# A change to a kernel

A Trainium2 kernel in raw Bass. Each change is traced through the code before it is run; then its result is given, and at the end why.

## The inputs

From the reference program:

~~~python
D_MODEL = 1024
BATCH = 1
SEQ = 256
DEPTH = 2
DEC_BATCH = 8
DEC_SEQ = 1
PAST_LEN = 256
PAGE_SIZE = 128
N_HEADS = 16
HEAD_DIM = D_MODEL // N_HEADS
MOBA_BLOCK = 256
MOBA_TOPK = 3
QUERY_CHUNK = 64
CONV_WIDTH = 31
D_FF = 2816
N_EXPERTS = 8
MOE_TOPK = 2
D_FF_EXPERT = 3584
EXPERT_GROUP = 128
N_ATTN_LAYERS = (DEPTH + 1) // 2
N_CONV_LAYERS = DEPTH // 2
LN_EPS = 1e-5
DEEPNORM_ALPHA = (2 * DEPTH) ** 0.25
DEEPNORM_BETA = (8 * DEPTH) ** -0.25
kernel_name = 'moba_conformer_moe_decoder_step'
~~~

The reference program's inputs, by name, type and shape:

~~~text
x_prompt: float32 [1, 256, 1024]
x_sample: float32 [8, 1, 1024]
cache_k: float32 [1, 20, 128, 16, 64]
cache_v: float32 [1, 20, 128, 16, 64]
state_conv: float32 [1, 8, 30, 1024]
page_table: int32 [8, 2]
c_prompt: float32 [1, 1024]
c_sample: float32 [8, 1024]
ada_w: float32 [2, 1024, 6144]
ada_b: float32 [2, 6144]
ln_g: float32 [2, 2, 1024]
ln_b: float32 [2, 2, 1024]
attn_w_qkv: float32 [1, 1024, 3072]
attn_w_o: float32 [1, 1024, 1024]
conv_w_pw1: float32 [1, 1024, 2048]
conv_b_pw1: float32 [1, 2048]
conv_w_dw: float32 [1, 31, 1024]
conv_b_dw: float32 [1, 1024]
conv_ln_g: float32 [1, 1024]
conv_ln_b: float32 [1, 1024]
conv_w_pw2: float32 [1, 1024, 1024]
conv_b_pw2: float32 [1, 1024]
ffn_w1: float32 [1, 1024, 2816]
ffn_w3: float32 [1, 1024, 2816]
ffn_w2: float32 [1, 2816, 1024]
moe_w_router: float32 [1, 1024, 8]
moe_b_router: float32 [1, 8]
moe_w1: float32 [1, 8, 1024, 3584]
moe_w3: float32 [1, 8, 1024, 3584]
moe_w2: float32 [1, 8, 3584, 1024]
~~~

## The kernel

This version passes the check below. Parts that the changes do not touch are left out, as marked.

~~~python
from contextlib import ExitStack
import concourse.bass as bass
from concourse import mybir
F32 = mybir.dt.float32
F32R = mybir.dt.float32r
I32 = mybir.dt.int32
U32 = mybir.dt.uint32
ALU = mybir.AluOpType
ACT = mybir.ActivationFunctionType
AX = mybir.AxisListType
P = 128
D = 1024
KC = D // P
TP = 256
NS = 8
T = TP + NS
# ... lines 17 to 23 left out
NE = 8
FE = 3584
SMALL = 64
COLUMNS = 3 * NE
MAX_SMALL = NE
# ... lines 29 to 32 left out
ALPHA = float(4.0 ** 0.25)
# ... lines 34 to 44 left out
PRM_LNG, PRM_LNB, PRM_PW1, PRM_BDW, PRM_CLG, PRM_CLB, PRM_PW2, PRM_DW = 96, 128, 160, 176, 184, 192, 200, 256
CHUNKS = ((0, 2), (2, 2), (4, 2), (6, 1))
NCH = len(CHUNKS)
WBUF = 3
# ... lines 49 to 61 left out
TURN_AT = [n + 2 for n in LAST_W3]
TURN_HALVES = {n + b: (p, b) for p, n in enumerate(TURN_AT[:-1]) for b in range(2)}
# ... lines 64 to 69 stand in the diff
          conv_b_dw, conv_ln_g, conv_ln_b, conv_w_pw2, conv_b_pw2, ffn_w1, ffn_w3, ffn_w2,
          moe_w_router, moe_b_router, moe_w1, moe_w3, moe_w2,
          y_prompt, y_sample, nk_prompt, nv_prompt, nk_sample, nv_sample, nc_prompt, nc_sample):
    ctx = ExitStack()
    with ctx:
# ... lines 75 to 77 left out
        def ev(name):
            if name not in sems:
                sems[name] = ctx.enter_context(nc.semaphore(name))
            return sems[name]
        ring = sb("ring", [P, RING, SLOTW])
        xT = sb("xT", [P, KC, T])
        hT = sb("hT", [P, KC, T])
        h_hi = sb("h_hi", [P, KC, T], F32R)
        h_lo = sb("h_lo", [P, KC, T], F32R)
        w_hi_all = sb("w_hi", [P, WBUF * SLOTW + KC * NS], F32R)
        w_lo_all = sb("w_lo", [P, WBUF * SLOTW + KC * NS], F32R)
# ... lines 89 to 91 left out
        zT = sb("zT", [P, KC, T])
        prm = sb("prm", [P, 512])
        adaT = sb("adaT", [P, 2, 48, 9])
        ident = sb("ident", [P, P])
        ones = sb("ones", [P, P])
        mean_w = sb("mean_w", [P, P])
        before = sb("before", [P, P])
        iota_slot = sb("iota_slot", [P, P])
        iota_e = sb("iota_e", [P, NE])
# ... lines 101 to 104 left out
        std = sb("std", [P, T])
        warm = sb("warm", [P, 1])
        rstd = sb("rstd", [P, T])
        t8 = sb("t8", [P, KC, NS])
        fuse_a = sb("fuse_a", [P, KC, 9])
        fuse_b = sb("fuse_b", [P, KC, 9])
        wr = sb("wr", [P, KC, NE])
# ... lines 112 to 166 left out
        sq = arena[:, 0:KC * T].rearrange("p (c t) -> p c t", t=T)
# ... lines 168 to 203 left out
        dif = sb("dif", [P, 3], at=moe)
        edif = sb("edif", [P, 3], at=moe)
        gts = sb("gts", [P, 3, 2], at=moe)
        oh = sb("oh", [P, 2, 3, NE], at=moe)
        sel = sb("sel", [P, 3, NE], at=moe)
        rank_w = sb("rank_w", [P, 3, COLUMNS + 1], at=moe)
        gate_w = sb("gate_w", [P, 3, COLUMNS + 1], at=moe)
# ... lines 211 to 349 left out
        class Steps:
            def __init__(self, eng, sem):
                self.eng, self.sem, self.n, self.open = eng, sem, {}, {}
            def __call__(self, ins, sem=None, by=1):
                sem = self.sem if sem is None else sem
# ... lines 355 to 358 left out
            def add(self, sem, by):
                self.settle()
                self.eng.sem_inc(sem, by)
# ... lines 362 to 364 left out
            def settle(self):
                for key, sem in self.open.items():
                    self.eng.wait_ge(sem, self.n[key])
                self.open = {}
            def announce(self, name):
                self.settle()
                self.eng.sem_inc(ev(name), 1)
        @block_.tensor
        def _(pe):
            def group(name):
                n = len(order)
                if n >= NBANK:
                    pe.wait_ge(psum_drained, n - NBANK + 1)
                order.append(name)
                where[name] = n
                return banks[:, n % NBANK, :]
            def filled(ins):
                ins.then_inc(psum_filled, 1)
# ... lines 383 to 474 left out
            def norm(i, z, s, rest=(KC - 2, KC - 1), beside=(), between=None):
                for c in rest:
                    mean_chunk(i, z, c)
                first = 1 if between is None else 0
                for f in beside[:first]:
                    ada_rows(*f)
                if between is not None:
                    between()
                for part in range(PARTS):
                    pe.wait_ge(ev("ln_squares_ready"), PARTS * i + part + 1)
                    for c in range(KC)[part * KC // PARTS:(part + 1) * KC // PARTS]:
                        mm = pe.matmul(stat2[:, 0:T], mean_w[:, :], s[:, c, :], start=(c == 0), stop=(c == KC - 1))
                mm.then_inc(ev("stats_filled"), 1)
                for f in beside[first:3]:
                    ada_rows(*f)
# ... lines 490 to 518 left out
            def kept(name):
                pe.wait_ge(psum_drained, where[name] + 1)
# ... lines 521 to 661 left out
            def taps(c):
# ... lines 663 to 671 left out
                filled(mm)
            for j in range(4):
                if j:
                    dense([("p1", j), ("p1g", j)], h_hi, h_lo)
                else:
# ... lines 677 to 680 left out
                    for k in range(KC):
                        bk = group(("stT", k))
                        for i in range(2):
                            mm = pe.transpose(bk[:, i * 120:(i + 1) * 120], st_rows[0:120, i, k * P:(k + 1) * P], ident[0:120, 0:120])
                        filled(mm)
# ... lines 686 to 698 left out
            norm(2, ydw, sq, beside=beside_norm[2], between=turn_u)
            behind = mean_behind(3, zT)
            dense_first(("p2", 0), "p2_x", lambda k: k // 2 + 1, behind)
            ada_rows(*beside_norm[2][3])
# ... lines 703 to 716 stand in the diff
            pe.wait_ge(ev("selected_ready"), 1)
            bk = group("ranks")
            for i, (t0, tn) in enumerate(TILES):
                for b in range(i):
                    pe.matmul(bk[0:tn, 8 * i:8 * i + 8], ones[:, 0:tn], sel[:, b, :], start=(b == 0), stop=False)
                mm = pe.matmul(bk[0:tn, 8 * i:8 * i + 8], before[0:tn, 0:tn], sel[0:tn, i, :], start=(i == 0), stop=True)
            for i, (t0, tn) in enumerate(TILES):
# ... lines 724 to 730 stand in the diff
                    for h, c0 in ((h_tok_hi, SMALL), (h_tok_lo, 0)):
                        for i, (t0, tn) in enumerate(TILES):
                            mm = pe.matmul(banks[:, b, :], sel_s[0:tn, i, c0:c0 + P], h[i][0:tn, b * 512:(b + 1) * 512],
                                           start=(c0 > 0 and i == 0), stop=(c0 == 0 and i == 2))
                    mm.then_inc(ev("small_rows_filled"), 1)
            def cols_small(w):
                pe.wait_ge(ev("small_rows_kept"), w + 1)
                for k in range(KC):
                    mm = pe.transpose(banks[:, 2 + k // 4, k % 4 * P:(k % 4 + 1) * P], out_sb[:, k * P:(k + 1) * P], ident[:, :])
                mm.then_inc(ev("small_x_filled"), 1)
            def rows_large(d):
                at, _room = row_places(d)
                pe.wait_ge(ev("large_sel_ready"), 1 if d is None else d + 1)
                for n, h in enumerate((h_tok_hi, h_tok_lo)):
                    for b in range(2):
                        for i, (t0, tn) in enumerate(TILES):
                            mm = pe.matmul(at[n][:, b, :], sel_m[0:tn, i, :], h[i][0:tn, b * 512:(b + 1) * 512],
                                           start=(i == 0), stop=(i == 2))
                    mm.then_inc(ev("large_rows_filled"), 1)
            def cols_large(d):
                at, room = row_places(d)
                for n in range(2):
                    pe.wait_ge(ev("large_rows_kept"), (0 if d is None else 2 * d) + n + 1)
                    for k in range(KC):
                        mm = pe.transpose(at[n][:, k // 4, k % 4 * P:(k % 4 + 1) * P], room[n][:, k * P:(k + 1) * P], ident[:, :])
                    mm.then_inc(ev("large_x_filled"), 1)
            def y_part(w, part):
                if part == 0:
                    pe.wait_ge(ev("moe_out_kept"), w + 1)
                    pe.wait_ge(ev("moe_gs_kept"), w + 1)
                    pe.wait_ge(ev("moe_y_zeroed"), 1)
# ... lines 762 to 778 left out
            def turn_large(w, p):
# ... lines 780 to 786 left out
                if CHUNKS[p][1] == 1:
                    pe.sem_inc(ev("moe_gT_filled"), 1)
            def unit(w, n, x_passes, g_passes):
# ... lines 790 to 815 left out
                mm.then_inc(ev("moe_units_used"), 1)
# ... lines 817 to 891 left out
            last = items(pe, lambda: small(0, first=True), lambda d: small(d + 1),
# ... lines 893 to 895 left out
            norm(4, zT, hT, range(KC))
            for half in range(2):
                pe.wait_ge(ev("y_ready"), half + 1)
                for i, (t0, tn) in enumerate(TILES):
                    bk = group(("y", half, i))
                    for c in range(4):
                        mm = pe.transpose(bk[0:tn, c * P:(c + 1) * P], xT[:, 4 * half + c, t0:t0 + tn], ident[:, :])
                    filled(mm)
        @block_.scalar
        def _(act):
            def see(name):
                n = where[name]
                act.wait_ge(psum_filled, n + 1)
# ... lines 909 to 921 stand in the diff
                act.wait_ge(ev("stats_filled"), 2 * i + 2)
                act.activation(std[:, :], banks[:, 7, 0:T], ACT.Sqrt, bias=eps_t[:, 0:1]).then_inc(ev("ln_std_ready"), 1)
# ... lines 924 to 936 left out
            def operand(i):
                for half in range(2):
                    c = slice(4 * half, 4 * half + 4)
                    act.wait_ge(ev("h_part_ready"), 2 * i + half + 1)
                    act.copy(h_hi[:, c, :], hT[:, c, :]).then_inc(ev("h_hi_ready"), 1)
            def keep(name, dst, src):
                act.copy(dst, src(see(name))).then_inc(ev("act_kept"), 1)
            def ada_row(layer, j):
                keep(("ada", layer, j), arow[(layer * 12 + j) % 4], lambda bk: bk[:, :])
            def stream_operand(n, stage, beside):
                for c in range(KC):
                    act.wait_ge(ev("x_rooted"), 4 * n + c // 2 + 1)
                    act.activation(h_hi[:, c, 0:TP], hT[:, c, 0:TP], ACT.Identity, bias=fuse_b[:, c, 0:1]).then_inc(ev(stage + "_hi_ready"), 1)
                    if c == 0:
                        act.wait_ge(ev("x_samples_ready"), n + 1)
                        act.copy(h_hi[:, :, TP:T], hT[:, :, TP:T]).then_inc(ev(stage + "_hi_ready"), 1)
                for f in beside[1:3]:
                    ada_row(*f)
            def affine(n, g, b):
                act.wait_ge(ev("z_rooted"), n + 1)
                for c in range(KC):
                    act.activation(xT[:, c, :], zT[:, c, :], ACT.Identity, bias=prm[:, b + c:b + c + 1],
                                   scale=prm[:, g + c:g + c + 1]).then_inc(ev("affine_ready"), 1)
# ... lines 960 to 962 left out
            for half in range(2):
                act.wait_ge(ev("first_modulation_ready"), half + 1)
                for c in range(4 * half, 4 * half + 4):
                    act.activation(h_hi[:, c, 0:TP], xT[:, c, 0:TP], ACT.Identity, bias=adaT[:, 0, c, 0:1],
                                   scale=adaT[:, 0, KC + c, 0:1]).then_inc(ev("qkv_x_hi_ready"), 1)
                    if c % 4 == 0:
                        h = slice(4 * half, 4 * half + 4)
                        act.wait_ge(ev("first_samples_ready"), half + 1)
                        act.copy(h_hi[:, h, TP:T], hT[:, h, TP:T]).then_inc(ev("qkv_x_hi_ready"), 1)
# ... lines 972 to 974 left out
            def exps(c):
                for hh in range(2):
                    act.wait_ge(ev("scores_ready"), 2 * c + hh + 1)
                    for i, cols in enumerate((slice(0, P), slice(P, 384))):
                        k = 2 * hh + i
                        last = act.activation(P_p[:, hh, cols], S_p[:, hh, cols], ACT.Exp, bias=st_p[:, 4 + k:5 + k],
                                              scale=0.125, accum_out=st_p[:, 8 + k:9 + k])
                        last.then_inc(ev("exps_ready"), 1)
            def attend(c):
                for hh in range(2):
                    act.copy(PT_p[:, hh, :], see(("probsT", c, hh))[:, 0:384]).then_inc(ev("probsT_kept"), 1)
            def keep_attention(c):
                act.copy(attn_hi[:, c, 0:TP], see(("attn", c))[:, 0:TP]).then_inc(ev("attn_hi_ready"), 1)
# ... lines 988 to 1007 left out
            act.activation(s_self[:, 5:6], s_self[:, 0:1], ACT.Exp, bias=s_self[:, 3:4],
                           scale=0.125).then_inc(ev("sample_exps_ready"), 1)
# ... lines 1010 to 1039 left out
            def diagonals(n0, n1):
                for n in range(n0, n1):
# ... lines 1042 to 1049 left out
                    act.activation(dw_diag[:, n % DIAGS, :], ident[:, :], ACT.Copy,
                                   scale=prm[:, PRM_DW + j * KC + c:PRM_DW + j * KC + c + 1]).then_inc(ev("diag_ready"), 1)
            for m in range(KC):
# ... lines 1053 to 1055 left out
                bk = see((g, m % 2))
                act.activation(sgc[:, m % 2, :], bk[:, 0:T], ACT.Sigmoid,
                               bias=prm[:, PRM_PW1 + KC + m:PRM_PW1 + KC + m + 1]).then_inc(ev("sigmoid_ready"), 1)
# ... lines 1059 to 1067 left out
            affine(1, PRM_LNG + KC, PRM_LNB + KC)
            norm(2, ydw, sq)
            act.activation(warm[:, 0:1], eps_t[:, 0:1], ACT.Silu)
            def conv_high(p):
                act.wait_ge(ev("conv_silu_ready"), 2 * p + 2)
                act.copy(h_hi[:, 2 * p:2 * p + 2, :], hT[:, 2 * p:2 * p + 2, :]).then_inc(ev("p2_x_hi_ready"), 1)
            for p in range(4):
                act.wait_ge(ev("conv_normed"), p + 1)
                for c in (2 * p, 2 * p + 1):
                    act.activation(hT[:, c, :], ydw[:, c, :], ACT.Silu, scale=prm[:, PRM_CLG + c:PRM_CLG + c + 1],
                                   bias=prm[:, PRM_CLB + c:PRM_CLB + c + 1]).then_inc(ev("conv_silu_ready"), 1)
# ... lines 1079 to 1082 left out
                ada_row(*f)
            for j in range(4):
# ... lines 1085 to 1104 stand in the diff
            def keep_small(w):
                act.wait_ge(ev("small_x_filled"), w + 1)
                act.copy(x_s[:, :, :, :].rearrange("p k s n -> p (k s n)"), flat(h3_b)).then_inc(ev("small_x_ready"), 1)
            def keep_rows_large(d):
                at, room = row_places(d)
                for n in range(2):
                    act.wait_ge(ev("large_rows_filled"), (0 if d is None else 2 * d) + n + 1)
                    act.copy(room[n], flat(at[n])).then_inc(ev("large_rows_kept"), 1)
            def keep_large(d):
                at, _room = row_places(d)
                for n in range(2):
                    act.wait_ge(ev("large_x_filled"), (0 if d is None else 2 * d) + n + 1)
                    act.copy(x_m[:, n, :, :].rearrange("p k n -> p (k n)"), flat(at[n])).then_inc(ev("large_x_ready"), 1)
            def keep_out(w):
                act.wait_ge(ev("moe_units_used"), ES * w + WBUF + ES)
                act.copy(out_sb, flat(out_b)).then_inc(ev("moe_out_kept"), 1)
            def used(w, n):
                act.wait_ge(ev("moe_units_used"), ES * w + WBUF + n + 1)
            def small(w, first=False):
                for n in range(ES):
                    if not first or n >= WBUF:
                        cast(w, n)
                    if n == WBUF - 1 and not first:
                        keep_out(w - 1)
                    if first and n == FIRST_ROWS_AT + WBUF:
                        keep_rows_large(None)
                    if first and n == FIRST_COLS_AT + WBUF:
                        keep_large(None)
                    for p, (j, wide) in enumerate(CHUNKS):
                        if n == LAST_W1[p] + WBUF:
                            used(w, LAST_W1[p])
                            if not first or p:
                                act.wait_ge(ev("moe_gT_filled"), 2 * (NCH * w + p))
                            act.copy(h_rows[:, 0, 0:512 * wide], flat(h1_b)[:, 0:512 * wide]).then_inc(ev("moe_h1_kept"), 1)
                        if n == LAST_W3[p] + WBUF:
                            used(w, LAST_W3[p])
                            act.copy(h_rows[:, 1, 0:512 * wide], flat(h3_b)[:, 0:512 * wide]).then_inc(ev("moe_h3_kept"), 1)
                        if n == TURN_AT[p] + WBUF:
# ... lines 1143 to 1146 left out
                        if n == min(TURN_AT[p] + WBUF + 2, ES - 2):
# ... lines 1148 to 1152 left out
            def large(d, w):
                for n in range(ES):
                    cast(w, n)
                    if n == WBUF - 1:
                        keep_out(w - 1)
                    for p, (j, wide) in enumerate(CHUNKS):
                        if n == LAST_W1[p] + WBUF:
# ... lines 1160 to 1162 left out
                        if n == TURN_AT[p] + WBUF:
                            act.wait_ge(ev("moe_gT_filled"), 2 * (NCH * w + p) + 2)
                            act.copy(g_buf[:, p % 2, 0:512 * wide], flat(t_b)[:, 0:512 * wide]).then_inc(ev("moe_g_hi_ready"), 1)
# ... lines 1166 to 1173 stand in the diff
                         lambda d, n_small: large(d, n_small + d + 1))
            keep_out(last)
            norm(4, zT[:, :, :], hT[:, :, :])
            for half in range(2):
                for i, (t0, tn) in enumerate(TILES):
                    act.copy(y_rows[i][0:tn, half * 512:(half + 1) * 512], see(("y", half, i))[0:tn, :]).then_inc(ev("y_tok_ready"), 1)
        @block_.vector
        def _(dve):
            step = Steps(dve, ev("vector_step"))
            settle, announce = step.settle, step.announce
# ... lines 1184 to 1192 left out
            def ada_row(layer, j):
                bk = take(("ada", layer, j))
                drained(dve.tensor_copy(arow[(layer * 12 + j) % 4], bk[:, :]))
                announce("ada_row_kept")
                pending.append((layer, j))
            def ada_turn():
# ... lines 1199 to 1201 left out
                bias = prm[:, layer * 48 + 4 * j:layer * 48 + 4 * j + 4].unsqueeze(2).to_broadcast([P, 4, 9])
                drained(dve.scalar_tensor_tensor(adaT[:, layer, 4 * j:4 * j + 4, :], bk[:, 0:36].rearrange("p (m n) -> p m n", n=9),
                                                 plus, bias, ALU.add, ALU.add))
# ... lines 1205 to 1244 left out
            def fuse(g, b, layer, k):
                scale, shift = (adaT[:, layer, kk * KC:(kk + 1) * KC, :] for kk in (k + 1, k))
                settle()
                for out, v in ((fuse_a, g), (fuse_b, b)):
                    step(dve.tensor_tensor(out[:, :, :], scale, prm[:, v:v + KC].unsqueeze(2).to_broadcast([P, KC, 9]), ALU.mult))
                settle()
                step(dve.tensor_tensor(fuse_b[:, :, :], fuse_b[:, :, :], shift, ALU.add))
            def norm_stream(n, z, stage, behind, beside):
# ... lines 1253 to 1255 left out
                for c in range(4):
                    step(dve.tensor_scalar(hT[:, c, 0:TP], z[:, c, 0:TP], fuse_a[:, c, 0:1], None, ALU.mult))
                step(dve.tensor_tensor(t8[:, :, :], z[:, :, TP:T], fuse_a[:, :, 1:9], ALU.mult))
                root(n)
                announce("ln_done")
                step(dve.tensor_tensor(t8[:, :, :], t8[:, :, :], rstd[:, TP:T].unsqueeze(1).to_broadcast([P, KC, NS]), ALU.mult))
                for p in range(4):
# ... lines 1263 to 1265 left out
                    step(dve.tensor_tensor(hT[:, c, 0:TP], hT[:, c, 0:TP], rstd[:, 0:TP].unsqueeze(1).to_broadcast([P, 2, TP]),
                                           ALU.mult), ev("x_rooted"))
                    if p == 0:
                        settle()
                        step(dve.tensor_tensor(hT[:, :, TP:T], t8[:, :, :], fuse_b[:, :, 1:9], ALU.add), ev("x_samples_ready"))
                hi_ready, lo_ready = ev(stage + "_hi_ready"), ev(stage + "_lo_ready")
                for c in range(KC):
                    dve.wait_ge(hi_ready, norm_chunk(c))
                    step(dve.scalar_tensor_tensor(h_lo[:, c, 0:TP], hT[:, c, 0:TP], fuse_b[:, c, 0:1], h_hi[:, c, 0:TP].bitcast(F32),
                                                  ALU.add, ALU.subtract), lo_ready)
                    if c == 0:
                        step(dve.tensor_tensor(h_lo[:, :, TP:T], hT[:, :, TP:T], h_hi[:, :, TP:T].bitcast(F32), ALU.subtract), lo_ready)
                for f in beside[:3]:
                    ada_row_kept(*f)
            def z_rooted(z):
                for s in (slice(0, 4), slice(4, 8)):
                    step(dve.tensor_tensor(z[:, s, :], z[:, s, :], rstd[:, :].unsqueeze(1).to_broadcast([P, 4, T]), ALU.mult))
                announce("z_rooted")
            def ada_row_kept(layer, j):
# ... lines 1285 to 1303 stand in the diff
                settle()
            def residual_chunk(layer, k, c, src, done):
                step(dve.tensor_tensor(t8[:, c, :], src[:, TP:T], adaT[:, layer, k * KC + c, 1:9], ALU.mult))
                done(dve.scalar_tensor_tensor(zT[:, c, 0:TP], src[:, 0:TP], col(layer, k, c), zT[:, c, 0:TP], ALU.mult, ALU.add))
                settle()
                step(dve.tensor_tensor(zT[:, c, TP:T], zT[:, c, TP:T], t8[:, c, :], ALU.add), ev("ln_chunk_ready"))
            def centre(i, z):
# ... lines 1311 to 1313 left out
                for part in range(PARTS):
                    c = slice(part * KC // PARTS, (part + 1) * KC // PARTS)
                    step(dve.tensor_tensor(z[:, c, :], z[:, c, :], mean.unsqueeze(1).to_broadcast([P, KC // PARTS, T]), ALU.subtract),
                         ev("ln_centered"))
            def root(i):
                dve.wait_ge(ev("ln_std_ready"), i + 1)
                step(dve.reciprocal(rstd[:, :], std[:, :]))
# ... lines 1321 to 1324 left out
            def affine(z, g, b):
                for c in range(KC):
                    step(dve.tensor_scalar(xT[:, c, :], z[:, c, :], prm[:, g + c:g + c + 1], prm[:, b + c:b + c + 1],
                                           ALU.mult, ALU.add))
                announce("ln_done")
# ... lines 1330 to 1333 left out
            announce("cT_ready")
            for k in range(KC):
                bk = take(("xT", k))
                drained(dve.tensor_copy(xT[:, k, :], bk[:, 0:T]))
# ... lines 1338 to 1378 left out
            def kept(name):
                assert order[taken[0]] == name, (order[taken[0]], name)
                taken[0] += 1
                act_kept[0] += 1
                dve.wait_ge(ev("act_kept"), act_kept[0])
                step.add(psum_drained, 1)
# ... lines 1385 to 1449 left out
            for n in range(KC):
# ... lines 1451 to 1458 left out
                for i in PAGES_AT[n]:
                    sample_scores(i)
                    if i == NS - 1:
                        dve.sem_inc(ev("sample_scores_ready"), 1)
# ... lines 1463 to 1558 left out
            def tap(j, c):
                ins = dve.scalar_tensor_tensor(ydw[:, c, 0:TP], up[:, c, j:j + TP], w_dw(j, c), ydw[:, c, 0:TP], ALU.mult, ALU.add)
# ... lines 1561 to 1569 left out
            for j in range(4):
                pair = (2 * j, 2 * j + 1)
                ba = [take((("p1", j), m)) for m in range(2)]
                for m in range(2):
# ... lines 1574 to 1576 left out
                    bias = prm[:, PRM_PW1 + c:PRM_PW1 + c + 1]
# ... lines 1578 to 1580 left out
                dve.sem_inc(ev("u_chunk_ready"), 1)
# ... lines 1582 to 1607 left out
            announce("u_ready")
# ... lines 1609 to 1615 left out
            announce("u_tok_ready")
            root(2)
            for p in range(4):
                c = slice(2 * p, 2 * p + 2)
                step(dve.tensor_tensor(ydw[:, c, :], ydw[:, c, :], rstd[:, :].unsqueeze(1).to_broadcast([P, 2, T]), ALU.mult), ev("conv_normed"))
            announce("ln_done")
            for p in range(4):
                c = slice(2 * p, 2 * p + 2)
                dve.wait_ge(ev("p2_x_hi_ready"), p + 1)
                step(dve.tensor_tensor(h_lo[:, c, :], hT[:, c, :], h_hi[:, c, :].bitcast(F32), ALU.subtract), ev("p2_x_lo_ready"))
# ... lines 1626 to 1629 left out
            for c in range(KC):
                bk = take((("p2", c // 2), c % 2))
# ... lines 1632 to 1634 left out
                if c == 1:
                    ada_row_kept(*beside_norm[2][3])
                    while pending:
                        ada_turn()
# ... lines 1639 to 1645 stand in the diff
                dve.tensor_tensor(lo, ring[:, pos_of(n), :], hi.bitcast(F32), ALU.subtract).then_inc(ev("moe_lo_ready"), 1)
            dve.wait_ge(ev("u_stored"), 32)
            step(dve.memset(logit[:, :, :], 0.0))
# ... lines 1649 to 1654 stand in the diff
            settle()
            for i in range(3):
# ... lines 1657 to 1660 left out
            step(dve.tensor_tensor(dif[:, :], top[:, :, 1], top[:, :, 0], ALU.subtract))
            announce("top_ready")
            step(dve.tensor_copy(topf[:, :, :], topi[:, :, 0:2]))
            settle()
            for k in range(2):
                for i in range(3):
                    step(dve.tensor_scalar(oh[:, k, i, :], iota_e[:, :], topf[:, i, k:k + 1], None, ALU.is_equal))
# ... lines 1668 to 1689 stand in the diff
                    cols = slice(half * 512, (half + 1) * 512)
                    dve.wait_ge(ev("h_tok_hi_ready"), 2 * i + half + 1)
                    drained(dve.tensor_tensor(h_tok_lo[i][0:tn, cols], bk[0:tn, :], h_tok_hi[i][0:tn, cols].bitcast(F32), ALU.subtract))
            bk = take("ranks")
            for i, (t0, tn) in enumerate(TILES):
                step(dve.scalar_tensor_tensor(rank_w[0:tn, i, 0:NE], bk[0:tn, 8 * i:8 * i + 8], 1.0, sel[0:tn, i, :],
                                              ALU.add, ALU.mult))
            settle()
            for i, (t0, tn) in enumerate(TILES):
                step(dve.tensor_scalar(rank_w[0:tn, i, 0:NE], rank_w[0:tn, i, 0:NE], -1.0, None, ALU.add))
# ... lines 1700 to 1703 left out
            dve.wait_ge(small_step, 1)
            dve.wait_ge(ev("moe_constants_ready"), 1)
# ... lines 1706 to 1715 stand in the diff
            for i, least in enumerate((0, SMALL, P, P + SMALL, 2 * P)):
                step(dve.tensor_scalar(over[:, i, :], cnt[:, :], float(least), None, ALU.is_gt))
            settle()
            step(dve.tensor_tensor(listed[:, 0:NE], over[:, 0, :], over[:, 1, :], ALU.subtract))
            step(dve.tensor_tensor(base_s[:, :], over[:, 1, :], over[:, 3, :], ALU.add))
            step(dve.tensor_copy(listed[:, NE:2 * NE], over[:, 1, :]))
            step(dve.tensor_copy(listed[:, 2 * NE:3 * NE], over[:, 3, :]))
            step(dve.tensor_scalar(rank_w[:, :, 2 * NE:3 * NE], rank_w[:, :, 0:NE], float(-P), None, ALU.add))
            step(dve.tensor_copy(rank_w[:, :, NE:2 * NE], rank_w[:, :, 0:NE]))
            settle()
            step(dve.tensor_tensor(listed[:, 0:NE], listed[:, 0:NE], over[:, 2, :], ALU.add))
            step(dve.tensor_scalar(base_s[:, :], base_s[:, :], float(P), None, ALU.mult))
            settle()
            step(dve.tensor_tensor(listed[:, 0:NE], listed[:, 0:NE], over[:, 3, :], ALU.subtract))
            step(dve.tensor_tensor(rank_w[:, :, 0:NE], rank_w[:, :, 0:NE],
                                   base_s[:, :].unsqueeze(1).to_broadcast([P, 3, NE]), ALU.subtract))
            settle()
            step(dve.tensor_tensor(listed[:, 0:NE], listed[:, 0:NE], over[:, 4, :], ALU.add))
# ... lines 1734 to 1743 left out
            n_all, n_small = total[:, COLUMNS - 1:COLUMNS], total[:, NE - 1:NE]
# ... lines 1745 to 1752 left out
            step(dve.tensor_tensor(at_place[:, :, :], iota_place[:, :].unsqueeze(2).to_broadcast([P, LIST, COLUMNS]),
                                   place[:, :].unsqueeze(1).to_broadcast([P, LIST, COLUMNS]), ALU.is_equal))
            settle()
            for k, value in ((0, column_v), (1, expert_v)):
                step(dve.tensor_tensor(at_value[:, :, :], at_place[:, :, :],
                                       value[:, :].unsqueeze(1).to_broadcast([P, LIST, COLUMNS]), ALU.mult))
# ... lines 1759 to 1763 left out
            announce("moe_list_ready")
# ... lines 1765 to 1784 left out
            def add_y(w, part):
                dve.wait_ge(ev("moe_y_filled"), 2 * w + part + 1)
                for b in range(2):
                    k = 4 * part + 2 * b
                    dve.tensor_tensor(zT[:, k:k + 2, :], zT[:, k:k + 2, :], banks[:, 4 + 2 * b:6 + 2 * b, 0:T], ALU.add)\
# ... lines 1790 to 1792 left out
                dve.tensor_copy(gs, banks[:, 7, 0:T]).then_inc(ev("moe_gs_kept"), 1)
            def small(w, first=False):
# ... lines 1795 to 1800 stand in the diff
                        if first:
                            dve.tensor_copy(gate_c[:, :], gate_w[:, :, 0]).then_inc(small_step, 1)
                            dve.wait_ge(small_step, 2)
                        else:
                            dve.wait_ge(ev("moe_gs_filled"), w)
                            c = dve.value_load(column_of[0:1, bass.ds(w - 1, 1)], min_val=0, max_val=COLUMNS - 1)
                            dve.tensor_copy(gate_c[:, :], gate_w[:, :, bass.ds(c, 1)].rearrange("p i o -> p (i o)")).then_inc(small_step, 1)
                            dve.wait_ge(small_step, 2 * w + 2)
                        gated(iota_twice, rank_c)
                    if n == GATE_ROWS_AT + WBUF:
# ... lines 1811 to 1814 left out
                    for p, (j, wide) in enumerate(CHUNKS):
                        if n == min(TURN_AT[p] + WBUF + 1, ES - 2):
# ... lines 1817 to 1820 left out
                        if n == min(TURN_AT[p] + WBUF + 2, ES - 2):
# ... lines 1822 to 1825 left out
            def large(d, w):
                for n in range(ES):
                    lower(w, n)
                    if n in (Y_AT[0] + WBUF, Y_AT[1] + WBUF):
                        add_y(w - 1, (n - WBUF) // Y_AT[1])
                    if n == GATE_AT:
                        dve.wait_ge(ev("moe_gs_filled"), w)
                        c = dve.value_load(column_of[0:1, bass.ds(w - 1, 1)], min_val=0, max_val=COLUMNS - 1)
                        dve.tensor_copy(gate_c[:, :], gate_w[:, :, bass.ds(c, 1)].rearrange("p i o -> p (i o)"))\
# ... lines 1835 to 1843 left out
                    for p, (j, wide) in enumerate(CHUNKS):
                        rows = h_rows[:, 0, 0:512 * wide]
                        if n == LAST_W3[p] + WBUF:
                            dve.wait_ge(ev("moe_units_used"), ES * w + WBUF + LAST_W3[p] + 1)
# ... lines 1848 to 1874 left out
        def _(sp):
# ... lines 1876 to 1910 left out
            for n, (_name, loads, _who) in enumerate(stream):
                if n < RING:
                    continue
                if n == index["qkv", 3]:
                    sp.dma_start(pages_sb[:, :], page_table.rearrange("(o n) g -> o (n g)", o=1)).then_inc(ev("pages_loaded"), 16)
                    sp.dma_start(wr[:, :, :], moe_w_router[0].rearrange("(k p) e -> p k e", p=P)).then_inc(ev("router_loaded"), 16)
# ... lines 1917 to 1960 left out
            for half in range(2):
                cols = slice(half * 512, (half + 1) * 512)
                for i, (t0, tn) in enumerate(TILES):
                    sp.wait_ge(ev("y_tok_ready"), 3 * half + i + 1)
                    dst = y_prompt[0, t0:t0 + tn, cols] if i < 2 else y_sample[:, 0, cols]
                    sp.dma_start(dst, y_rows[i][0:tn, cols]).then_inc(ev("y_stored"), 16)
            sp.wait_ge(ev("y_stored"), 16 * 6)
        @block_.gpsimd
        def _(pool):
# ... lines 1970 to 1976 left out
            pool.sem_inc(ev("ident_ready"), 1)
# ... lines 1978 to 2010 left out
            pool.sem_inc(ev("constants_ready"), 1)
# ... lines 2012 to 2020 left out
            pool.wait_ge(ev("ln_done"), 2)
            for i in range(2):
                pool.dma_start(st_rows[0:120, i, :], state_conv[0].rearrange("n j d -> (n j) d")[120 * i:120 * (i + 1), :])\
                    .then_inc(ev("state_loaded"), 16)
# ... lines 2025 to 2032 stand in the diff
                do(pool.affine_select(out=joint[:, :], in_=joint[:, :], compare_op=ALU.not_equal, fill=1.0, base=-SMALL * n,
                                      pattern=[[-1, SMALL]], channel_multiplier=1))
            do(pool.iota(iota_twice[:, :], pattern=[[0, 2], [1, SMALL]], base=0, channel_multiplier=0, allow_small_or_imprecise_dtypes=True))
# ... lines 2036 to 2041 stand in the diff
        'ada_w', 'ada_b', 'ln_g', 'ln_b', 'attn_w_qkv', 'attn_w_o', 'conv_w_pw1', 'conv_b_pw1', 'conv_w_dw',
# ... lines 2043 to 2065 left out
~~~

## The check

Each version is built for the chip and then run in the instruction-level simulator with its race detector on. The run must end, and the outputs must be finite and agree with the reference within bounds. A version can fail by a data race, a semaphore race, a deadlock, NaN or inf, wrong values, a read of memory that it has not written, or a refusal by the build. The simulator fills memory that was never written with NaN and refuses most reads of bytes that still belong to an earlier tile.

## Change 1, to the kernel above

~~~diff
--- before.py
+++ after.py
@@ -64,6 +64,7 @@
 ROWS_AT_SMALL = (ES - 7, ES - 6)
 Y_AT = (2, 5)
 FIRST_ROWS_AT, FIRST_COLS_AT = 4, 6
+LATE_AFFINE_AT, LATE_GATES_AT = 5, 8
 GATE_AT, GATE_ROWS_AT, NEXT_AT, GATHER_AT = 10, 24, 24, ES - 5
 def build(nc, x_prompt, x_sample, cache_k, cache_v, state_conv, page_table, c_prompt, c_sample,
           ada_w, ada_b, ln_g, ln_b, attn_w_qkv, attn_w_o, conv_w_pw1, conv_b_pw1, conv_w_dw,
@@ -703,14 +704,21 @@
             while pending:
                 ada_turn()
             dense([("p2", j) for j in range(1, 4)], h_hi, h_lo, behind)
+            pe.sem_inc(ev("moe_units_used"), WBUF)
             norm(3, zT, sq)
-            pe.wait_ge(ev("router_x_ready"), 1)
             pe.wait_ge(ev("router_loaded"), 32)
+            bk = group("logitsT")
+            for half in range(2):
+                pe.wait_ge(ev("router_p_ready"), 4 * half + 4)
+                pe.wait_ge(ev("router_s_ready"), half + 1)
+                for k in range(4 * half, 4 * half + 4):
+                    mm = pe.matmul(bk[0:NE, 0:T], wr[:, k, :], hT[:, k, :], start=(k == 0), stop=(k == KC - 1))
+            filled(mm)
+            kept("logitsT")
             bk = group("logits")
             for i, (t0, tn) in enumerate(TILES):
                 pe.matmul(bk[0:tn, 8 * i:8 * i + 8], ones[0:1, 0:tn], br[:, :], start=True, stop=False)
-                for k in range(KC):
-                    mm = pe.matmul(bk[0:tn, 8 * i:8 * i + 8], hT[:, k, t0:t0 + tn], wr[:, k, :], start=False, stop=(k == KC - 1))
+                mm = pe.matmul(bk[0:tn, 8 * i:8 * i + 8], std[0:NE, t0:t0 + tn], ident[0:NE, 0:NE], start=False, stop=True)
             filled(mm)
             for i, (t0, tn) in enumerate(TILES):
                 turn(("h_tok", i), lambda c: hT[:, c, t0:t0 + tn], tn, 2)
@@ -724,7 +732,6 @@
                 mm = pe.matmul(bk[:, 24:32], ones[0:tn, :], sel[0:tn, i, :], start=(i == 0), stop=(i == 2))
             filled(mm)
             pe.wait_ge(psum_drained, len(order))
-            pe.sem_inc(ev("moe_units_used"), WBUF)
             def rows_small(w, halves=range(2)):
                 pe.wait_ge(ev("small_sel_ready"), w + 1)
                 for b in halves:
@@ -909,13 +916,15 @@
                 return banks[:, n % NBANK, :]
             def free(name):
                 act.wait_ge(psum_drained, where[name] + 1)
-            def norm(i, z, s, beside=(), weighted=False):
+            def norm(i, z, s, beside=(), weighted=False, between=None):
                 for part in range(PARTS):
                     c = slice(part * KC // PARTS, (part + 1) * KC // PARTS)
                     act.wait_ge(ev("ln_centered"), PARTS * i + part + 1)
                     act.activation(s[:, c, :], z[:, c, :], ACT.Square).then_inc(ev("ln_squares_ready"), 1)
                 for f in beside[:1]:
                     ada_row(*f)
+                if between is not None:
+                    between()
                 if weighted:
                     for c in range(4, KC):
                         act.activation(hT[:, c, 0:TP], z[:, c, 0:TP], ACT.Copy, scale=fuse_a[:, c, 0:1]).then_inc(ev("weighted_ready"), 1)
@@ -1085,20 +1094,28 @@
                 split_behind(("p2", j))
                 if j == 0:
                     ada_row(*beside_norm[2][3])
-            norm(3, zT[:, :, :], sq)
             def cast(w, n):
                 act.wait_ge(slot_sem[pos_of(n)], w * (16 * ES // RING) + moe_loaded(n))
                 act.wait_ge(ev("moe_units_used"), ES * w + n + 1)
                 act.copy(w_unit(n)[0], ring[:, pos_of(n), :]).then_inc(ev("moe_hi_ready"), 1)
+            see((("p2", 3), 1))
+            cast(0, 0)
+            norm(3, zT[:, :, :], sq, between=lambda: cast(0, 1))
+            cast(0, 2)
+            for half in range(2):
+                act.wait_ge(ev("router_z_ready"), half + 1)
+                for c in range(4 * half, 4 * half + 4):
+                    act.activation(hT[:, c, 0:TP], zT[:, c, 0:TP], ACT.Identity, bias=fuse_b[:, c, 0:1],
+                                   scale=fuse_a[:, c, 0:1]).then_inc(ev("router_p_ready"), 1)
+            keep("logitsT", std[0:NE, :], lambda bk: bk[0:NE, 0:T])
             act.wait_ge(ev("u_stored"), 32)
             for i, (t0, tn) in enumerate(TILES):
                 for half in range(2):
                     bk = see((("h_tok", i), half))
                     cols = slice(half * 512, (half + 1) * 512)
                     act.copy(h_tok_hi[i][0:tn, cols], bk[0:tn, :]).then_inc(ev("h_tok_hi_ready"), 1)
-                if i == 0:
-                    act.wait_ge(ev("top_ready"), 1)
-                    act.activation(edif[:, :], dif[:, :], ACT.Exp).then_inc(ev("gate_exps_ready"), 1)
+            act.wait_ge(ev("top_ready"), 1)
+            act.activation(edif[:, :], dif[:, :], ACT.Exp).then_inc(ev("gate_exps_ready"), 1)
             def keep_rows_small(w):
                 act.wait_ge(ev("small_rows_filled"), 2 * w + 2)
                 act.copy(out_sb, flat(h1_b)).then_inc(ev("small_rows_kept"), 1)
@@ -1166,8 +1183,6 @@
                             if p == NCH - 1:
                                 keep_rows_large(d + 1)
                 keep_large(d + 1)
-            for n in range(WBUF):
-                cast(0, n)
             keep_rows_small(0)
             keep_small(0)
             last = items(act, lambda: small(0, first=True), lambda d: small(d + 1),
@@ -1285,19 +1300,16 @@
                 kept(("ada", layer, j))
                 announce("ada_row_kept")
                 pending.append((layer, j))
-            def norm_modulate(n, z, g, b):
+            def norm_modulate(n, z):
                 rstd_ready(n, z)
                 for half in range(2):
                     s = slice(4 * half, 4 * half + 4)
-                    step(dve.tensor_tensor(z[:, s, :], z[:, s, :], rstd[:, :].unsqueeze(1).to_broadcast([P, 4, T]), ALU.mult))
+                    step(dve.tensor_tensor(z[:, s, :], z[:, s, :], rstd[:, :].unsqueeze(1).to_broadcast([P, 4, T]), ALU.mult),
+                         ev("router_z_ready"))
                     settle()
-                    for c in range(4 * half, 4 * half + 4):
-                        step(dve.tensor_scalar(hT[:, c, 0:TP], z[:, c, 0:TP], fuse_a[:, c, 0:1], fuse_b[:, c, 0:1], ALU.mult, ALU.add))
                     step(dve.tensor_tensor(t8[:, s, :], z[:, s, TP:T], fuse_a[:, s, 1:9], ALU.mult))
                     settle()
-                    step(dve.tensor_tensor(hT[:, s, TP:T], t8[:, s, :], fuse_b[:, s, 1:9], ALU.add))
-                announce("router_x_ready")
-                affine(z, g, b)
+                    step(dve.tensor_tensor(hT[:, s, TP:T], t8[:, s, :], fuse_b[:, s, 1:9], ALU.add), ev("router_s_ready"))
             def residual_start():
                 settle()
                 step(dve.tensor_scalar(zT[:, :, :], xT[:, :, :], ALPHA, None, ALU.mult))
@@ -1639,7 +1651,7 @@
                     fuse(PRM_LNG + 2 * KC, PRM_LNB + 2 * KC, 1, 3)
                 if c % 2:
                     split_behind(("p2", c // 2))
-            norm_modulate(3, zT[:, :, :], PRM_LNG + 2 * KC, PRM_LNB + 2 * KC)
+            norm_modulate(3, zT[:, :, :])
             def lower(w, n):
                 dve.wait_ge(ev("moe_hi_ready"), ES * w + n + 1)
                 hi, lo = w_unit(n)
@@ -1649,6 +1661,8 @@
             step(dve.memset(rank_w[:, :, :], -1.0))
             step(dve.memset(gate_w[:, :, :], 0.0))
             settle()
+            lower(0, 0)
+            kept("logitsT")
             bk = take("logits")
             for i, (t0, tn) in enumerate(TILES):
                 (drained if i == 2 else step)(dve.tensor_copy(logit[0:tn, i, :], bk[0:tn, 8 * i:8 * i + 8]))
@@ -1668,22 +1682,6 @@
             settle()
             step(dve.tensor_tensor(sel[:, :, :], oh[:, 0, :, :], oh[:, 1, :, :], ALU.add))
             announce("selected_ready")
-            dve.wait_ge(ev("gate_exps_ready"), 1)
-            step(dve.tensor_scalar(dif[:, :], edif[:, :], 1.0, None, ALU.add))
-            settle()
-            step(dve.reciprocal(gts[:, :, 0], dif[:, :]))
-            settle()
-            step(dve.tensor_tensor(gts[:, :, 1], edif[:, :], gts[:, :, 0], ALU.mult))
-            settle()
-            for i in range(3):
-                step(dve.tensor_scalar(gate_w[:, i, 0:NE], oh[:, 0, i, :], gts[:, i, 0:1], None, ALU.mult))
-            settle()
-            for i in range(3):
-                step(dve.scalar_tensor_tensor(gate_w[:, i, 0:NE], oh[:, 1, i, :], gts[:, i, 1:2], gate_w[:, i, 0:NE],
-                                              ALU.mult, ALU.add))
-            settle()
-            for g in range(1, 3):
-                step(dve.tensor_copy(gate_w[:, :, g * NE:(g + 1) * NE], gate_w[:, :, 0:NE]))
             for i, (t0, tn) in enumerate(TILES):
                 for half in range(2):
                     bk = take((("h_tok", i), half))
@@ -1706,10 +1704,30 @@
             for i in range(3):
                 last = dve.tensor_scalar(sel_s[:, i, :], iota_mid[:, :], rank_c[:, i:i + 1], None, ALU.is_equal)
             last.then_inc(ev("small_sel_ready"), 1)
-            for n in range(WBUF):
+            for n in range(1, WBUF):
                 lower(0, n)
+            def late_affine():
+                affine(zT[:, :, :], PRM_LNG + 2 * KC, PRM_LNB + 2 * KC)
+                step(dve.tensor_scalar(xT[:, :, :], xT[:, :, :], ALPHA, None, ALU.mult))
+            def late_gates():
+                dve.wait_ge(ev("gate_exps_ready"), 1)
+                step(dve.tensor_scalar(dif[:, :], edif[:, :], 1.0, None, ALU.add))
+                settle()
+                step(dve.reciprocal(gts[:, :, 0], dif[:, :]))
+                settle()
+                step(dve.tensor_tensor(gts[:, :, 1], edif[:, :], gts[:, :, 0], ALU.mult))
+                settle()
+                for i in range(3):
+                    step(dve.tensor_scalar(gate_w[:, i, 0:NE], oh[:, 0, i, :], gts[:, i, 0:1], None, ALU.mult))
+                settle()
+                for i in range(3):
+                    step(dve.scalar_tensor_tensor(gate_w[:, i, 0:NE], oh[:, 1, i, :], gts[:, i, 1:2], gate_w[:, i, 0:NE],
+                                                  ALU.mult, ALU.add))
+                settle()
+                for g in range(1, 3):
+                    step(dve.tensor_copy(gate_w[:, :, g * NE:(g + 1) * NE], gate_w[:, :, 0:NE]))
+                settle()
             step(dve.memset(scan[:, :, :], 0.0))
-            step(dve.tensor_scalar(xT[:, :, :], xT[:, :, :], ALPHA, None, ALU.mult))
             step(dve.tensor_scalar(cnt[:, 0:1], cnt[:, 0:1], float(-SMALL), None, ALU.add))
             step(dve.tensor_scalar(rank_w[:, :, 0], rank_w[:, :, 0], float(-SMALL), None, ALU.add))
             settle()
@@ -1795,6 +1813,10 @@
                 for n in range(ES):
                     if not first or n >= WBUF:
                         lower(w, n)
+                    if first and n == LATE_AFFINE_AT:
+                        late_affine()
+                    if first and n == LATE_GATES_AT:
+                        late_gates()
                     if not first and n in (Y_AT[0] + WBUF, Y_AT[1] + WBUF):
                         add_y(w - 1, (n - WBUF) // Y_AT[1])
                     if n == GATE_AT:
@@ -2025,8 +2047,7 @@
             pool.wait_ge(ev("u_tok_ready"), 1)
             store(nc_prompt[0, 0], u_p, "u_stored")
             store(nc_sample[0, :, CW - 2, :], u_s, "u_stored")
-            pool.wait_ge(ev("ln_done"), 4)
-            pool.memset(zT[:, :, :], 0.0).then_inc(ev("moe_y_zeroed"), 1)
+            pool.wait_ge(ev("router_s_ready"), 2)
             pool.wait_ge(ev("u_stored"), 32)
             do(pool.memset(joint[:, :], 0.0))
             for n in range(2):
@@ -2036,6 +2057,8 @@
             do(pool.memset(iota_mid[:, :], -1024.0))
             do(pool.iota(iota_mid[:, SMALL:2 * SMALL], pattern=[[1, SMALL]], base=0, channel_multiplier=0, allow_small_or_imprecise_dtypes=True))
             pool.sem_inc(ev("moe_constants_ready"), 1)
+            pool.wait_ge(ev("ln_done"), 4)
+            pool.memset(zT[:, :, :], 0.0).then_inc(ev("moe_y_zeroed"), 1)
             pool.wait_ge(ev("state_stored"), 16)
             pool.wait_ge(ev("kv_stored"), 64)
 _INS = ['x_prompt', 'x_sample', 'cache_k', 'cache_v', 'state_conv', 'page_table', 'c_prompt', 'c_sample',
~~~

### Trace

1. Hunks in order.
- Constants LATE_AFFINE_AT=5 and LATE_GATES_AT=8.
- PE: `moe_units_used` += WBUF moves before `norm(3)`. A new group "logitsT" (one bank, [8,264]) reads `wr` and `hT`, and "logits" now reads `std[0:8]` and `ident`.
- ACT: `norm` gains `between`. Casts 0..2 move around norm(3), ACT writes the prompt part of `hT`, `std[0:8]` is reused, and the Exp moves after the h_tok copies.
- DVE: `norm_modulate` loses the prompt `hT` work and the affine, and posts `router_z_ready` and `router_s_ready`. `lower(0,0)` and `kept("logitsT")` are added. The gates and the affine move into small(0).
- Pool: the joint and iota work waits `router_s_ready` 2; the `zT` memset goes last.

2. Early release of the weight buffers. `pe.sem_inc(ev("moe_units_used"), WBUF)` follows the p2 matmuls in program order, and the PSUM page of the Trainium skill says a sequencer increment can fire while matmuls are still running. Can `cast(0,0)` overwrite `w_hi` under p2? ACT first runs `see((("p2", 3), 1))`, a wait on `psum_filled`, which is attached to the last matmul of the last p2 group. Matmuls complete in program order, so every p2 read of `w_hi` and `w_lo` is over. DVE's subtraction that read the p2 `w_hi` fed those matmuls, so it is over too. The `see` is what makes the cast safe.

3. `w_lo`: `lower(0,0)` waits `moe_hi_ready` >= 1, and DVE has already taken all eight p2 groups. `lower(0,1)` and `lower(0,2)` follow in `range(1, WBUF)`. Units 0,1,2 are each cast once (before norm, between, after) and lowered once; small(first) starts at n=3. The counts agree.

4. Could a cast before norm(3) deadlock? It waits for a ring load and for `moe_units_used` >= 1..3. PE posts 3 before norm(3), and the ACT work that p2 needs, its splits among it, is already issued. The load side depends on the left-out queue code, so that part stays unseen. The printed lines show no cycle.

5. `hT` and `zT`. DVE multiplies z half 0, posting `router_z_ready` 1. ACT waits 1 and writes c=0..3 prompt columns. DVE writes columns 256..263 and posts `router_s_ready` 1. Half 1 gives 2 and 2. PE waits `router_p_ready` 4 then 8 and `router_s_ready` 1 then 2. The regions are disjoint: DVE's z half 1 is not what ACT reads for half 0. Old `hT` readers are ACT's `conv_high` copies on the same queue and DVE's h_lo subtractions, which fed p2. `fuse_a` and `fuse_b` are steps issued back at the p2 residual loop; later `settle` calls, in `residual_chunk` and between the modulate steps, precede their use. For half 0, the `settle` inside `residual_chunk` for a later c covers the fuse, provided the left-out condition puts the fuse before the last chunk. If it came at the last chunk, `root`'s dependence on `ln_std_ready` would still need a settle from left-out lines; the old code read `fuse_a` in the same place.

6. `std`. DVE's `reciprocal(rstd, std)` is followed by the z multiply that posts `router_z_ready`. ACT waits for it, and for `psum_filled` of logitsT, before `keep("logitsT", std[0:NE, :], ...)`. So the old value is consumed. PE reads `std` after its own `kept("logitsT")`, a wait on `psum_drained`, raised by DVE's `step.add(psum_drained, 1)` after its `act_kept` wait. `std` is next written in norm(4), far behind h_tok and the MoE.

7. Group order. PE appends "logitsT", "logits", then h_tok. DVE calls `kept("logitsT")` then `take("logits")`, so the assert holds and `act_kept` rises by one on both sides. The bank index shifts by one. `group` waits n-NBANK+1, and the MoE banks are entered only after `psum_drained` reaches len(order).

8. Matmul legality. logitsT: wr [128,8] by hT [128,264] gives 8 x 264 floats, 1056 bytes in a 2 KiB bank, start at k=0 and stop at k=7. logits: the bias row has start, then std[0:8, tn] with ident[0:8,0:8] accumulates. For tile 1 start clears the bits in the bank, but tile 0 is already complete, and columns 8i differ. All are fp32. Transposing through the identity leaves the logits equal to the old ones up to rounding.

9. Moved gates. Does anything use `gate_w` before n=8? The first printed read is `dve.tensor_copy(gate_c[:, :], gate_w[:, :, 0])` at GATE_AT=10, and `late_gates` ends with `settle()`. ACT's Exp waits `top_ready`, announced before `selected_ready`. Its h_tok copies need PE turns after logits; DVE no longer waits for the Exp before draining h_tok. No cycle. `dif` is rewritten only after `gate_exps_ready`. Whether other left-out lines read `gate_w` is unseen.

10. Moved affine. At n=5 `affine` writes xT, announces `ln_done` (settling), then multiplies by ALPHA. Pool waits `ln_done` 4 before zeroing `zT`, so DVE's read is over. ACT's `zT` reads ended before `act_kept`, which DVE awaited earlier. PE's `y_part` waits `moe_y_zeroed`, and `add_y` follows PE; the first use is in item 1.

11. Pool order. Formerly `ln_done` 4 came before the constants; leaving it there would hang, since DVE awaits `moe_constants_ready` before small(0). The diff puts it after `pool.sem_inc(ev("moe_constants_ready"), 1)`. The replacement `router_s_ready` 2 comes after stats and root, so `sq` in the arena has been read. Removed `router_x_ready` has its printed waiter removed as well.

12. Nothing found fails. The riskiest access is `cast(0,0)` overwriting `w_hi` after an early `sem_inc`, closed by `see((("p2", 3), 1))`. A remaining doubt is an unseen waiter on `ln_done` 4 or an unseen alias. The forecast is a pass.

Verdict before the run: it passes the check (chance of passing: 83 in 100).

### Result

The version passed the check. It also gave the right result on a Trainium2 chip.

## Why change 1 passed

A near version deadlocked:

~~~text
DeadlockException: Deadlock detected!
simulate(): machine quiescent with 56 timeline(s) still parked — deadlock:
  core 0 I-10353: parked on SemWait { wait: SyncWait { sync_type: semaphore, id: 217, ant_name: Some("moe_constants_ready"), wait_mode: sem_ge_imm, wait_value: Some(1), wait_reg: None }, receive_overhead_ns: 7 }
  core 0 I-11806: parked on SemWait { wait: SyncWait { sync_type: semaphore, id: 157, ant_name: Some("moe_lo_ready"), wait_mode: sem_ge_imm, wait_value: Some(2), wait_reg: None }, receive_overhead_ns: 0 }
[cut]
~~~

From that version to this one:

~~~diff
--- before.py
+++ after.py
@@ -2048,6 +2048,5 @@
             store(nc_prompt[0, 0], u_p, "u_stored")
             store(nc_sample[0, :, CW - 2, :], u_s, "u_stored")
-            pool.wait_ge(ev("ln_done"), 4)
-            pool.memset(zT[:, :, :], 0.0).then_inc(ev("moe_y_zeroed"), 1)
+            pool.wait_ge(ev("router_s_ready"), 2)
             pool.wait_ge(ev("u_stored"), 32)
             do(pool.memset(joint[:, :], 0.0))
@@ -2059,4 +2058,6 @@
             do(pool.iota(iota_mid[:, SMALL:2 * SMALL], pattern=[[1, SMALL]], base=0, channel_multiplier=0, allow_small_or_imprecise_dtypes=True))
             pool.sem_inc(ev("moe_constants_ready"), 1)
+            pool.wait_ge(ev("ln_done"), 4)
+            pool.memset(zT[:, :, :], 0.0).then_inc(ev("moe_y_zeroed"), 1)
             pool.wait_ge(ev("state_stored"), 16)
             pool.wait_ge(ev("kv_stored"), 64)
~~~

The place most easily broken is the Pool queue, because the change moves the post it waits on. `affine` ends in `announce("ln_done")`, and it now runs from `late_affine()` at `LATE_AFFINE_AT` = 5 inside `small(0)`. DVE gets there only after `dve.wait_ge(ev("moe_constants_ready"), 1)`, then `lower(0, 1)` and `lower(0, 2)`. Pool posts that semaphore itself.

The near version keeps `pool.wait_ge(ev("ln_done"), 4)` and the `zT` memset ahead of `pool.sem_inc(ev("moe_constants_ready"), 1)`. Pool then waits for a post that DVE issues only after Pool's own post. The message fits: I-10353 is parked on `moe_constants_ready` at 1, likely the DVE wait. I-11806 is parked on `moe_lo_ready` at 2, so `lower(0, 0)` had run and `lower(0, 1)` had not. The shown part of the message does not name the engines, and Pool's own parked wait is not shown.

This version waits `router_s_ready` at 2, which DVE posts in `norm_modulate` before it needs the constants. Pool posts the constants, and only then waits `ln_done` at 4 and zeroes `zT`. That wait still orders the memset after the affine's reads of `zT`. The rule comes from the code: a queue must not wait for a post that lies behind its own later post.

The trace in hindsight. The forecast was right. Step 11 decided it: it names the hang that the near version shows and the reordering that removes it.

Step 5 is false in "the old code read `fuse_a` in the same place". The old read was on DVE, after the `settle()` that follows the multiply. The new first read is on ACT, after `router_z_ready`, which the multiply posts ahead of that `settle()`. The race detector raised nothing there in this run.

Step 12 names the `w_hi` cast as the riskiest access, but the near version broke on the Pool order of step 11.

Step 5 is also false in calling the `fuse` condition left out: the numbered lines and the diff put the call under `if c == 1:`, well before the last chunk.

Steps 4 and 9 leaned on left-out lines for the ring loads and other `gate_w` readers. The pass settles these for the simulator, as it does step 12's doubts about `ln_done` and aliases; the chip run gave right results.

To carry over. When work that posts a semaphore is moved later on one engine, list every waiter on that post and check that no waiter's queue still owes, behind the wait, a post that the moved work's engine needs first.
